# A change to a kernel

A Trainium2 kernel in raw Bass. Each change is traced through the code before it is run; then its result is given, and at the end why.

## The inputs

From the reference program:

~~~python
D_MODEL = 1024
BATCH = 1
SEQ = 512
DEPTH = 2
GRID_W = 64
CTX_LEN = 256
EPS = 1e-6
CONV_K = 3
DN_HEADS = 4
DN_DK = 128
DN_DV = 128
DN_DIRS = 2
DN_CHUNK = 64
ATT_HEADS = 8
ATT_KV_HEADS = 2
ATT_HD = 64
ATT_GROUPS = ATT_HEADS // ATT_KV_HEADS
Q_BLOCK = 128
ROPE_THETA = 10000.0
ROPE_AXIS_DIM = ATT_HD // 2
SC_DIM = D_MODEL
D_FF = 2816
N_EVEN = (DEPTH + 1) // 2
N_ODD = DEPTH // 2
DN_K_W = DN_HEADS * DN_DK
DN_V_W = DN_HEADS * DN_DV
DN_SCAL_W = DN_DIRS * DN_HEADS
ATT_Q_W = ATT_HEADS * ATT_HD
ATT_KV_W = ATT_KV_HEADS * ATT_HD
OFF_DN_K = 0
OFF_DN_V = OFF_DN_K + DN_K_W
OFF_DN_ALPHA = OFF_DN_V + DN_V_W
OFF_DN_BETA = OFF_DN_ALPHA + DN_SCAL_W
OFF_ATT_K = OFF_DN_BETA + DN_SCAL_W
OFF_ATT_V = OFF_ATT_K + ATT_KV_W
KV_COLS = OFF_ATT_V + ATT_KV_W
QO_DN_Q = 0
QO_DN_G = QO_DN_Q + DN_K_W
QO_ATT_Q = QO_DN_G + DN_V_W
Q_COLS = QO_ATT_Q + ATT_Q_W
PROJ_COLS = KV_COLS + Q_COLS
MIX_W = DN_V_W + ATT_Q_W
kernel_name = 'hybrid_deltanet_gqa_shortconv_dit_trunk'
~~~

The reference program's inputs, by name, type and shape:

~~~text
x: float32 [1, 512, 1024]
c: float32 [1, 1024]
ctx: float32 [1, 256, 1024]
c_ctx: float32 [1024]
mod_w: float32 [2, 1024, 6144]
mod_b: float32 [2, 6144]
norm_mix_pre: float32 [2, 1024]
norm_mix_post: float32 [2, 1024]
norm_ffn_pre: float32 [2, 1024]
norm_ffn_post: float32 [2, 1024]
hyb_w_in: float32 [1, 1024, 2832]
hyb_w_out: float32 [1, 1024, 1024]
dn_conv_w: float32 [1, 3, 1536]
dn_a_log: float32 [1, 2, 4]
dn_dt_bias: float32 [1, 2, 4]
dn_out_norm: float32 [1, 128]
att_q_norm: float32 [1, 64]
att_k_norm: float32 [1, 64]
sc_w_in: float32 [1, 1024, 3072]
sc_conv_w: float32 [1, 3, 1024]
sc_w_out: float32 [1, 1024, 1024]
ffn_w_up: float32 [2, 1024, 5632]
ffn_conv_w: float32 [2, 3, 2816]
ffn_w_down: float32 [2, 2816, 1024]
~~~

## The kernel

This version passes the check below. Parts that the changes do not touch are left out, as marked.

~~~python
import numpy as np
from contextlib import ExitStack
import concourse.bass as bass
from concourse import mybir
F32 = mybir.dt.float32
F32R = mybir.dt.float32r
ALU = mybir.AluOpType
ACT = mybir.ActivationFunctionType
AX = mybir.AxisListType
P = 128
D_MODEL, SEQ, CTX = 1024, 512, 256
ALL = CTX + SEQ
# ... lines 13 to 16 left out
HEADS, DK = 4, 128
DIRS = 2
A_HEADS, A_KV, HD = 8, 2, 64
GRID_W, ROPE_THETA = 64, 10000.0
NT = ALL // P
NTC = CTX // P
NL = NT - NTC
# ... lines 24 to 41 left out
def hybrid_trunk(nc, A, out):
    ctx = ExitStack()
    with ctx:
# ... lines 45 to 53 left out
        def view(tile, pat, **k):
            return tile[:, :].rearrange(pat, **k)
# ... lines 56 to 73 left out
        def region(name, cols, at, dt=F32):
            return place(name, cols, dt, R + int(at * K))
# ... lines 76 to 91 left out
        mraw_a = [place(f"mod_raw_a{i}", 16 * P, F32, a0) for i, a0 in
                  enumerate([ring_at + KC * UW * 4 * j for j in range(2, 6)] + [R + j * K for j in (32, 40, 96, 104)])]
# ... lines 94 to 96 left out
        mraw_e = [view(place(f"mod_raw_e{i}", KC * UW, F32, a0), "p (k n) -> p k n", n=UW)
                  for i, a0 in enumerate((tmp_at, R + 73 * K))]
# ... lines 99 to 106 left out
        kT = view(region("kT", HEADS * ALL, 0), "p (h t) -> p h t", t=ALL)
        qT = view(region("qT", HEADS * SEQ, 12), "p (h t) -> p h t", t=SEQ)
        vT = view(region("vT", HEADS * ALL, 20), "p (h t) -> p h t", t=ALL)
        gT = view(region("gT", HEADS * SEQ, 32), "p (h t) -> p h t", t=SEQ)
        aq = view(region("aq", HEADS * SEQ, 40), "p (h t) -> p h t", t=SEQ)
        ak = region("ak", ALL, 48)
        av = region("av", ALL, 51)
        ab = region("ab", ALL, 54)
        nsm = region("item_dev", 96, 57)
        sqt = [region(f"sqt{i}", ALL, 63 + 3 * i) for i in range(2)]
# ... lines 117 to 120 left out
        S = [view(region(f"S{d}", HEADS * P, 65 + 2 * d), "p (h t) -> p h t", t=P) for d in range(2)]
# ... lines 122 to 129 left out
        kd = [heads(region(f"dn_kd{d}", HEADS * P, a0)) for d, a0 in enumerate((55, 62))]
        XT = [[heads(region(f"dn_xt{d}{i}", HEADS * P, a0)) for i, a0 in enumerate(at)] for d, at in enumerate(((71, 73), (81,)))]
        X = [[heads(region(f"dn_x{d}{i}", HEADS * P, a0)) for i, a0 in enumerate(at)] for d, at in enumerate(((75,), (77, 79)))]
# ... lines 133 to 148 left out
        aq_lo = view(region("aq_lo", HEADS * SEQ, 96, F32R), "p (h t) -> p h t", t=SEQ)
        ak_hi = region("ak_hi", ALL, 104, F32R)
# ... lines 151 to 164 stand in the diff
        def bank(b, n=512, o=0):
            return PS[:, b * 512 + o:b * 512 + o + n]
        sems = {}
        def sem(name):
            if name not in sems:
                sems[name] = ctx.enter_context(nc.semaphore(name))
            return sems[name]
# ... lines 172 to 187 left out
        NPAIR, NITEM = HEADS, HEADS * NT
        VALUE_LAG = 2
        MIX_DONE = (3, 4, 5, 6, 1, 2, 7, 8)
        COLUMN_LAG = 4
        HALF = [slice(0, HD), slice(HD, 2 * HD)]
# ... lines 193 to 195 left out
        def mod_block(g, lag):
            i, odd = divmod(g - lag, 2)
# ... lines 198 to 203 stand in the diff
        def slot_of(j):
            if j < LATE:
# ... lines 206 to 241 left out
        C = lambda k, n=1: const[:, k:k + n, :].rearrange("p k n -> p (k n)")
        ident, ones = C(C_ID), C(C_ONE)
# ... lines 244 to 247 left out
        R1C, R2C, SXX, SU, SV = (dev[:, 2 * NL + NL * i:3 * NL + NL * i] for i in range(5))
# ... lines 249 to 261 left out
        def norm_sums(j, q):
            return bank(sum_bank(j, q), NL, NL * q)
        def bc(a, n):
            return a.unsqueeze(2).to_broadcast([a.shape[0], a.shape[1], n])
# ... lines 266 to 275 left out
        def conv_jobs(u):
            if u < 4 or u in (6, 7):
                kind, first = (kT, 0) if u < 2 else (vT, 4) if u < 4 else (qT, 8)
                for stream in ("ctx", "lat") if u < 4 else ("lat",):
                    for r in range(2):
                        hd = 2 * (u % 2) + r
                        cols = slice(0, SEQ) if u > 4 else slice(0, CTX) if stream == "ctx" else slice(CTX, ALL)
                        yield stream, r, kind[:, hd, cols], hyb_bank(u, stream, r), first + hd
        items = ([(kT[:, h, :], ALL) for h in range(HEADS)] + [(qT[:, h, :], SEQ) for h in range(HEADS)]
                 + [(aq[:, h, :], SEQ) for h in range(HEADS)] + [(ak[:, :], ALL)])
# ... lines 286 to 290 left out
        def item_col(e, j):
            return e * NT + j if e < 4 else 4 * NT + (e - 4) * NL + j if e < 8 else 4 * (NT + NL) + 2 * (NL * (e - 8) + j)
        item_cols = [slice(0, 4 * NT), slice(4 * NT, 4 * (NT + NL)), slice(4 * (NT + NL), 4 * (NT + NL) + 8 * NL + 2 * NT)]
        def att_part(l):
            if l < 4:
                return aq[:, l, :], item_col(8 + l, 0), vec[:, 0, V_QN:V_QN + 1]
            cols, j = ((slice(CTX, ALL), NTC), (slice(0, CTX), 0))[l - 4]
            return ak[:, cols], item_col(12, j), vec[:, 0, V_KN:V_KN + 1]
        def rope_tile(l):
            e = ROPE_ORDER[l]
            return aq[:, e, :] if e < 4 else ak[:, CTX:ALL]
# ... lines 302 to 307 left out
        def _(sp):
# ... lines 309 to 317 left out
            def mod_source(j):
                layer, part = divmod(8 + j, MODS // 2)
# ... lines 320 to 326 left out
            def load_mod_pair(j):
# ... lines 328 to 333 left out
                    sp.wait_ge(sem("Z"), 4 * NT)
                elif s == 5:
# ... lines 336 to 342 stand in the diff
            def raw_free(u):
                sp.wait_ge(sem("w_lo"), cnt(u - 1))
# ... lines 345 to 352 left out
            sp.dma_start(alog[:, 0:8], A["dn_a_log"][0].rearrange("d h -> (d h)").unsqueeze(0).to_broadcast([P, 8])).then_inc(sem("gate_in"), 16)
            sp.dma_start(alog[:, 8:16], A["dn_dt_bias"][0].rearrange("d h -> (d h)").unsqueeze(0).to_broadcast([P, 8])).then_inc(sem("gate_in"), 16)
            for u in range(2, 12):
# ... lines 356 to 369 left out
                else:
                    for r in range(2):
                        for a in range(2):
                            o, to = O_AQ + a * 4 * HD + (2 * (u - 10) + r) * HD, r * P + a * HD
                            sp.dma_start(rv[s][:, :, to:to + HD], w_in[:, :, o:o + HD]).then_inc(sem(f"w_raw{s}"), 16)
                for j in early_at(u - 2):
                    load_early(j)
            def load_wout(u):
# ... lines 378 to 381 left out
                for a in range(2):
                    part = w_out[512 + 256 * a:768 + 256 * a, cols]
                    sp.dma_start(rv[s][HD * a:HD * (a + 1), 4:8, :], part.rearrange("(t p) n -> p t n", p=HD)).then_inc(sem(f"w_raw{s}"), 16)
# ... lines 385 to 442 left out
            sp.wait_ge(sem("stored"), 16 * NL)
        @block.tensor
        def _(pe):
            mm, tr = nc.tensor.matmul, nc.tensor.transpose
# ... lines 447 to 464 left out
            def mod_column(b, m, acc):
                mm(bank(b, 1, m), acc, ones[:, 0:1], start=True, stop=True).then_inc(sem("mod_done"), 1)
# ... lines 467 to 499 left out
            tr(bank(6, 2 * KC, P), vrow[cr, 0, :], const[cr, C_ID, cr]).then_inc(sem("cT"), 1)
# ... lines 501 to 597 left out
            def att_rows(l):
# ... lines 599 to 601 left out
                for j in range(t.shape[1] // P):
                    for half in range(2):
                        c = c0 + 2 * j + half
                        i = mm(bank(6, P, j * P)[HD * half:HD * (half + 1)], nsm[:, c:c + 1].to_broadcast([P, HD]),
                               ident, start=True, stop=True)
# ... lines 607 to 690 left out
                    pe.wait_ge(sem("S"), k - 1)
# ... lines 692 to 743 left out
                pe.wait_ge(sem("S"), k - 1)
                gate_rows(k, 4 + k % 2).then_inc(sem("gc"), 1)
            def row_fill(p, j, f):
# ... lines 747 to 749 left out
                else:
                    pe.wait_ge(sem("mx"), maxima(n))
# ... lines 752 to 758 stand in the diff
                        m = mm(bank(2 + half, 384), q[r, p, qs], k[r, ks], start=i == 0, stop=i == 2)
                m.then_inc(sem("sc"), 1)
            def value_turns():
                pe.wait_ge(sem("XF"), 2 * NT)
                for n in range(NT):
                    i = tr(bank(n // 4, P, P * (n % 4)), av[:, n * P:(n + 1) * P], ident)
                i.then_inc(sem("V"), 1)
            def scores_turned(g):
# ... lines 767 to 773 stand in the diff
                    pe.wait_ge(sem("pexp"), g - 1)
                if n == 0:
                    pe.wait_ge(sem("dg"), p + 1)
                ks = slice(n * P, (n + 1) * P)
                for i, (k, q) in enumerate(((ak_hi, aq_hi), (ak_hi, aq_lo), (ak_lo, aq_hi))):
                    for half, r in enumerate(HALF):
                        mm(bank(b + half), k[r, ks], q[r, p, :], start=i == 0, stop=False)
# ... lines 781 to 811 stand in the diff
                mod_column(column_bank(j), column_at(j) + part, slot_tile(j)[:, 0, part * P:(part + 1) * P])
            def head_sums(h):
                pe.wait_ge(sem("osq"), 2 * h + 1)
                for j in range(NL):
                    i = mm(bank(2, 1, 448 + NL * h + j), osq[:, j * P:(j + 1) * P], ones[:, 0:1], start=True, stop=True)
                i.then_inc(sem("osq"), 1)
# ... lines 818 to 824 stand in the diff
                    i = tr(bank(3, P, j * P), odev[:, NL * h + j:NL * h + j + 1].to_broadcast([P, P]), ident)
                i.then_inc(sem("osd"), 1)
# ... lines 827 to 879 left out
            def warm(b, n):
                for i in range(n):
                    mm(bank(b), ident, const[:, C_ID:C_ID + 4, :].rearrange("p k n -> p (k n)"), start=True, stop=True)
            for j in range(2, NL):
                for f in range(2):
                    row_fill(0, j, f)
            for g in range(NITEM + VALUE_LAG):
                p, n = divmod(g, NT)
                fills = p + 1 < NPAIR and n < 4
                if g < NITEM:
# ... lines 890 to 896 left out
                    head_sums(g - 12)
                for j in columns:
# ... lines 899 to 906 stand in the diff
                    mod_part(j, 1)
# ... lines 908 to 918 stand in the diff
            slot = [0]
            def first_pair(b0, U, h_count, b_warm, lag=3):
# ... lines 921 to 940 left out
            def sum_of(src, j, q, first=False, last=False):
                for n in range(NL):
                    i = mm(bank(sum_bank(j, q), 1, NL * q + n), src[:, n * P:(n + 1) * P], ones[:, 0:1],
                           start=first and n == 0, stop=last and n == NL - 1)
# ... lines 945 to 976 left out
            def out_units(u0, j, when):
                b0 = out_base(j)
                for u in range(4):
# ... lines 980 to 982 left out
                    if u == 0:
                        if j:
                            pe.wait_ge(sem("scb"), KC - 2)
# ... lines 986 to 995 stand in the diff
                                hi, lo = tcol(r)(wh, k), tcol(r)(wl, k)
                                mm(bank(b0 + r), hi, mix_hi[:, k, :], start=k == 0, stop=False)
# ... lines 998 to 1002 left out
                    for r in range(2):
# ... lines 1004 to 1008 left out
                            mod_columns(range(SC0 + 3 * t - 6, min(SC0 + 3 * t, PAIRS)))
                        bank_free(j, t)
# ... lines 1011 to 1017 stand in the diff
                            i = last_tile(j, bank(b0 + t % 4), tcol(r), KC, mix_hi, mix_lo, s)
                        i.then_inc(sem("tile"), 1)
            def turn_tile(src, n_done):
# ... lines 1021 to 1023 left out
                for n in range(NL):
                    i = tr(bank(spare(3), P, n * P), src[:, n * P:(n + 1) * P], ident)
                i.then_inc(sem("tg"), 1)
            def turn_last(c):
                pe.wait_ge(sem("yev"), 3 * KC + c + 1)
                for n in range(NL):
                    i = tr(bank(spare(3) + 1 + n // 2, P, 2 * P * (n % 2) + P * (c - TURNED)), y[:, c, n * P:(n + 1) * P], ident)
# ... lines 1031 to 1127 left out
        def _(act):
            def split_hi(u, s):
                act.wait_ge(sem(f"w_raw{s}"), rawcount(u, s))
                act.wait_ge(sem("tile"), cnt(2 * u - 2))
                nc.scalar.activation(whi[s][:, :], raw[s][:, :], ACT.Copy).then_inc(sem("w_hi"), 1)
# ... lines 1133 to 1147 left out
            def mod_copy(n):
                act.wait_ge(sem("mod_a"), KC)
                nc.scalar.activation(mod_row[0:2, n * SEQ:(n + 1) * SEQ], bank(n)[0:2], ACT.Copy).then_inc(sem("mrow"), 1)
# ... lines 1151 to 1160 left out
            for half in range(2):
                act.dma_start(vrow[V_QN:V_QN + 1, 0, half * HD:(half + 1) * HD], A["att_q_norm"]).then_inc(sem("vec_in"), 16)
                act.dma_start(vrow[V_KN:V_KN + 1, 0, half * HD:(half + 1) * HD], A["att_k_norm"]).then_inc(sem("vec_in"), 16)
# ... lines 1164 to 1188 left out
            def group_sd(g):
                act.wait_ge(sem("nst"), ITEM_GROUPS[g][-1] + 1)
                nc.scalar.activation(nsm[:, item_cols[g]], bank(ITEM_BANK[g])[:, item_cols[g]], ACT.Sqrt,
                                     scale=1.0 / HD if g == 2 else 1.0, bias=eps[:, :]).then_inc(sem("nsd"), 1)
            dnw = lambda k, j: vec[:, 2, 12 * k + j:12 * k + j + 1]
            for u in range(U_WOUT):
# ... lines 1195 to 1198 left out
                for stream, r, dst, ps, j in jobs:
# ... lines 1200 to 1203 left out
                    nc.scalar.activation(dst, ps, ACT.Copy, scale=dnw(1, j)).then_inc(sem("cv1"), 1)
# ... lines 1205 to 1254 left out
            def gather(k):
# ... lines 1256 to 1258 left out
                for q in range(P // B32):
                    b = slice(B32 * q, B32 * (q + 1))
                    i = nc.scalar.activation(g[b, m0:m0 + HEADS, :], L[k][b, :, b], ACT.Copy)
                i.then_inc(sem("gat"), 1)
            def operand_hi(i):
                src, hi, _ = split_part(i)
                act.wait_ge(sem("rope"), i + 1)
                nc.scalar.activation(hi, src, ACT.Copy).then_inc(sem("qkh"), 1)
# ... lines 1267 to 1273 left out
            for s in range(NT):
                k = 2 * s
                act.wait_ge(sem("rp"), k + 2)
                nc.scalar.activation(flat(rvb[1]), bank(5), ACT.Copy).then_inc(sem("rv1"), 1)
                act.wait_ge(sem("vnp"), k + 1)
                nc.scalar.activation(flat(vnb[0]), bank(4), ACT.Copy).then_inc(sem("vn0"), 1)
# ... lines 1280 to 1287 left out
                if s == 4:
                    act.wait_ge(sem("ex"), 4 * NT)
                    act.wait_ge(sem("inv"), 6)
                    for i in range(3):
                        operand_hi(i)
                if s == 5:
                    for i in range(3, 5):
# ... lines 1295 to 1308 stand in the diff
                slot = mraw_c[slot_of(j)]
                if half == 0:
                    act.wait_ge(sem(f"mod_in{slot_of(j)}"), landed(j))
                for k in range(4 * half, 4 * half + 4):
# ... lines 1313 to 1328 stand in the diff
                if g == 16:
                    act.wait_ge(sem("osq"), 2 * HEADS)
                    act.wait_ge(sem("mx"), maxima(8 * NPAIR))
                    nc.scalar.activation(odev[:, :], bank(2, HEADS * NL, 448), ACT.Sqrt, scale=1.0 / DK,
# ... lines 1333 to 1341 stand in the diff
                    nc.scalar.activation(osq[:, :], oT[:, g - 11, :], ACT.Square).then_inc(sem("osq"), 1)
                if 19 <= g < 23:
                    act.wait_ge(sem("on"), 2 * (g - 19) + 2)
                    nc.scalar.activation(mix_hi[:, g - 19, :], oT[:, g - 19, :], ACT.Copy).then_inc(sem("on_hi"), 1)
# ... lines 1346 to 1352 stand in the diff
            act.wait_ge(sem("norm_w"), 2)
            def y_squares(j, t):
# ... lines 1355 to 1384 left out
            def ffn(f, U_UP, U_DOWN):
                cw = lambda k, j: vec[:, 3 + f, bass.ds(j + 22 * k, 1)]
                def up_pair(i, par, j0):
# ... lines 1388 to 1391 left out
                    for r in range(2):
                        act.wait_ge(sem("mid"), cnt(tl(r) - 3))
                        nc.scalar.activation(tmp[2 * par + r][:, :], bank(up_base(f, par) + r), ACT.Copy, scale=cw(1, 2 * i + (2 * j0 + r))).then_inc(sem("c1"), 1)
# ... lines 1395 to 1401 left out
                    for r in range(2):
                        act.wait_ge(sem("g_free"), tl(r) + 1)
                        nc.scalar.activation(mid_hi[:, bass.ds(2 * i + (2 * j0 + r), 1), :].rearrange("p c t -> p (c t)"), tmp[2 * par + r][:, :], ACT.Copy).then_inc(sem("ghi"), 1)
# ... lines 1405 to 1426 left out
            def turned(g, dst):
                act.wait_ge(sem("tg"), g + 1)
                nc.scalar.activation(dst, bank(spare(3)).rearrange("p (n t) -> p n t", t=P), ACT.Copy).then_inc(sem("te"), 1)
# ... lines 1430 to 1434 left out
            def cx(i, par, j0):
                tl = lambda r: 2 * i + (2 * j0 + r)
                for part in range(2):
                    act.wait_ge(sem("tile"), 4 * i + (2 * (U_SCIN + 2 * j0 + part) + 2))
                    split_hi(2 * i + (U_SCIN + 2 * j0 + part + 2), part)
                    for r in range(2):
                        if part == 0:
                            act.wait_ge(sem("scv"), cnt(tl(r) - 3))
                            nc.scalar.activation(tmp[2 * par + r][:, :], bank(up_base(1, par) + r), ACT.Copy).then_inc(sem("scc"), 1)
                        else:
                            act.wait_ge(sem("scu"), tl(r) + 1)
                            nc.scalar.activation(cv[:, bass.ds(tl(r), 1), :].rearrange("p c t -> p (c t)"), tmp[2 * par + r][:, :], ACT.Copy, scale=scw(1, tl(r))).then_inc(sem("scv1"), 1)
# ... lines 1447 to 1451 left out
            def gate_b(i):
                for s in range(2):
                    act.wait_ge(sem("tile"), 4 * i + (2 * (U_SCIN + 8 + s) + 2))
                    split_hi(2 * i + (U_SCIN + 8 + s + 2), s)
                    for r in range(2):
                        t = 4 * i + (2 * s + r)
                        act.wait_ge(sem("scb"), t + 1)
                        nc.scalar.activation(mix_hi[:, bass.ds(t, 1), :].rearrange("p c t -> p (c t)"), tmp[2 * s + r][:, :], ACT.Copy).then_inc(sem("mhi"), 1)
# ... lines 1460 to 1466 left out
        def _(dve):
# ... lines 1468 to 1471 left out
            def rstd(idx, n):
                dve.wait_ge(sem("sd"), idx + 1)
                cols = slice(NL * idx, NL * idx + n // P)
                V.reciprocal(dev[:, cols], dev[:, cols]).then_inc(sem("rstd"), 1)
            def apply_pre(hb, X, t4, row, n, pre, shift, hi, lo):
                def low(c):
                    dve.wait_ge(sem("h_hi"), KC * hb + c + 1)
                    V.scalar_tensor_tensor(out=lo[:, c, :], in0=t4[c % 2][:, 0:n], scalar=shift(c),
                                               in1=f32(hi[:, c, :]), op0=ALU.add, op1=ALU.subtract).then_inc(sem("h"), 1)
# ... lines 1481 to 1509 left out
            V.tensor_tensor(modv[:, 0, 0:16, :], bank(0, 32).rearrange("p (m w) -> p m w", w=2),
                            bc(vec[:, 1, 0:16], 2), ALU.add).then_inc(sem("modv"), 1)
# ... lines 1512 to 1522 left out
            def recip(g):
                dve.wait_ge(sem("nsd"), g + 1)
                V.reciprocal(nsm[:, item_cols[g]], nsm[:, item_cols[g]]).then_inc(sem("nrc"), 1)
# ... lines 1526 to 1532 left out
            for u in range(U_WOUT):
# ... lines 1534 to 1536 left out
                for stream in ("ctx", "lat"):
                    mine = [j for j in jobs if j[0] == stream]
                    for _, r, dst, ps, j in mine:
                        dve.wait_ge(sem("cv1"), cnt(n1 + 2 - r if stream == "ctx" else n1 + 1))
                        n = dst.shape[1]
                        V.scalar_tensor_tensor(out=dst[:, 1:n], in0=ps[:, 0:n - 1], scalar=dnw(0, j), in1=dst[:, 1:n],
                                                   op0=ALU.mult, op1=ALU.add).then_inc(sem("cv2"), 1)
                        n1 += 1
                    for _, r, dst, ps, j in mine:
                        dve.wait_ge(sem("cv2"), n2 + 1)
                        n = dst.shape[1]
                        V.scalar_tensor_tensor(out=dst[:, 0:n - 1], in0=ps[:, 1:n], scalar=dnw(2, j),
                                                   in1=dst[:, 0:n - 1], op0=ALU.mult, op1=ALU.add).then_inc(sem("ev"), 1)
                        n2 += 1
                if not jobs:
                    for e in EVENTS:
# ... lines 1553 to 1556 left out
                        ps = hyb_bank(*e)
# ... lines 1558 to 1563 left out
                        elif u == 5:
                            dst, ps = ab[0:16, cols], ps[0:16]
# ... lines 1566 to 1569 left out
                        V.tensor_copy(dst, ps).then_inc(sem("ev"), 1)
                early_products(u)
                if u == 8:
# ... lines 1573 to 1576 left out
                    V.tensor_tensor(smallv[:, 7], abt[:, :, 0:8], bh(alog[:, 8:16], NT), ALU.add).then_inc(sem("z"), 1)
# ... lines 1578 to 1581 left out
                if u == 9:
                    dve.wait_ge(sem("gate_v"), 1)
                    dve.wait_ge(sem("gate_a"), 4)
                    V.tensor_tensor(smallv[:, 5], smallv[:, 5], smallv[:, 6], ALU.add).then_inc(sem("gate_v"), 1)
# ... lines 1586 to 1590 left out
            sums = bank(5, 192).rearrange("p (j n c) -> p j n c", j=3, c=8)[:, :, 0:NT]
# ... lines 1592 to 1596 left out
            V.tensor_tensor(smallv[:, 4], sums[:, 2], smallv[:, 2], ALU.subtract).then_inc(sem("gcv"), 1)
            V.tensor_copy(smallv[:, 5], sums[:, 2]).then_inc(sem("gcv"), 1)
# ... lines 1599 to 1608 left out
            def vec_part(l, m, n, b, at):
                V.tensor_tensor(modv[:, l, m:m + n, 0], bank(b, n, at), vec[:, 1, MODS * l + m:MODS * l + m + n],
                                ALU.add).then_inc(sem("modv"), 1)
# ... lines 1612 to 1624 left out
            def rope(l):
# ... lines 1626 to 1631 left out
                if 1 <= l <= 5:
                    dve.wait_ge(sem("shuf"), 2 * l)
                    dve.wait_ge(sem("rcos"), l)
                    V.tensor_tensor(rope_tile(l - 1), rope_tile(l - 1), tmp[(l - 1) % 4][:, :], ALU.add).then_inc(sem("rope"), 1)
# ... lines 1636 to 1642 left out
            def gathered(g):
                dve.wait_ge(sem("gat"), 2 * GROUP * (g + 1))
                dve.wait_ge(sem("unit"), 2)
                V.transpose(fin[g][:, :], gat[g][:, :]).then_inc(sem("inv"), 1)
            def eliminate(g, j):
# ... lines 1648 to 1650 left out
                if j == 0:
                    dve.wait_ge(sem("inv"), 3 * g + 1)
# ... lines 1653 to 1655 left out
                V.tensor_tensor(p, x[:, 0:j + 1, j:j + 1].to_broadcast(shape),
                                f[:, j, j + 1:B32].unsqueeze(1).to_broadcast(shape), ALU.mult).then_inc(sem("elim"), 1)
                dve.wait_ge(sem("elim"), 2 * ((B32 - 1) * g + j) + 1)
                V.tensor_tensor(x[:, 0:j + 1, j + 1:B32], x[:, 0:j + 1, j + 1:B32], p, ALU.subtract).then_inc(sem("elim"), 1)
            def inverted(g):
                dve.wait_ge(sem("elim"), 2 * (B32 - 1) * (g + 1))
                V.transpose(fin[g][:, :], tinv[:, :].rearrange("p (c i) -> p i c", i=B32)).then_inc(sem("inv"), 1)
                V.transpose(gat[g][:, :], tinv[:, :]).then_inc(sem("inv"), 1)
            def masked(k, level):
                d = k % 2
                dve.wait_ge(sem("Z"), z_count(k // 2, level, d))
                if level == 0:
# ... lines 1668 to 1670 left out
                    V.tensor_tensor(all_high32(zs[d]), bank(2 * d + 1, 2 * P).rearrange("p (h r x) -> p h r x", h=HEADS, r=2),
                                    mask.unsqueeze(1).to_broadcast([P, HEADS, 2, B32]), ALU.mult).then_inc(sem("zs"), 1)
# ... lines 1673 to 1675 left out
            def joined(k):
                d = k % 2
                dve.wait_ge(sem("dT"), 2 * k + 1)
                V.tensor_tensor(all_high32(XT_of(k)), all_high32(XT_of(k)), bank(2 * d + 1, 2 * P).rearrange("p (h r x) -> p h r x", h=HEADS, r=2), ALU.add).then_inc(sem("Xa"), 1)
                dve.wait_ge(sem("dT"), 2 * k + 2)
                V.tensor_tensor(all_low32(X_of(k)), all_low32(X_of(k)), bank(2 * d, 2 * P).rearrange("p (h r x) -> p h r x", h=HEADS, r=2), ALU.add).then_inc(sem("Xa"), 1)
# ... lines 1682 to 1716 left out
                    dve.wait_ge(sem("S"), k - 1)
# ... lines 1718 to 1721 left out
                i.then_inc(sem("S"), 1)
# ... lines 1723 to 1834 left out
            def late_adds(j):
                t, n = slot_tile(j), late_sums(j) - 3
                dve.wait_ge(sem("mod_prod"), j - EARLY // 2 + 1)
                V.tensor_tensor(t[:, 0:4, :], t[:, 0:4, :], t[:, 4:8, :], ALU.add).then_inc(sem("late"), 1)
                dve.wait_ge(sem("late"), n + 1)
                V.tensor_tensor(t[:, 0:2, :], t[:, 0:2, :], t[:, 2:4, :], ALU.add).then_inc(sem("late"), 1)
# ... lines 1841 to 1843 left out
                V.tensor_tensor(sums_tile(j), t[:, 0, :], t[:, 1, :], ALU.add).then_inc(sem("late"), 1)
            for j in range(2, NL):
# ... lines 1846 to 1862 stand in the diff
            def gated(h):
                dve.wait_ge(sem("osd"), h + 3)
                V.scalar_tensor_tensor(out=oT[:, h, :], in0=oT[:, h, :], scalar=vec[:, 0, V_DNOUT:V_DNOUT + 1],
                                       in1=bank(3), op0=ALU.mult, op1=ALU.mult).then_inc(sem("on"), 1)
                dve.wait_ge(sem("on"), 2 * h + 1)
                V.tensor_tensor(oT[:, h, :], oT[:, h, :], gT[:, h, :], ALU.mult).then_inc(sem("on"), 1)
# ... lines 1869 to 1872 left out
            for g in range(NITEM):
                p, n = divmod(g, NT)
# ... lines 1875 to 1881 stand in the diff
                    if n == 3:
                        row_peak(p + 1)
                if p and n == 4:
                    inverse_sums(p - 1)
                if g == 17:
                    dve.wait_ge(sem("osd"), 1)
                    V.reciprocal(odev[:, :], odev[:, :]).then_inc(sem("osd"), 1)
                if p and n == 5:
                    heads_normed(p - 1)
                if 18 <= g < 22:
# ... lines 1892 to 1897 stand in the diff
            inverse_sums(3)
            heads_normed(3)
# ... lines 1900 to 1902 left out
            def y_tile(j, t):
# ... lines 1904 to 1909 left out
                if j < 3 and 1 <= t < ACC:
                    dve.wait_ge(sem("xz"), xz_count(j, t))
                    V.tensor_tensor(tmp[3][:, :], tmp[3][:, :], qx[t % 2][:, :], ALU.add).then_inc(sem("xz"), 1)
# ... lines 1913 to 1921 left out
            def boundary(j, u, pre, hb, shift):
                dve.wait_ge(sem("sd"), 2 * j + 3)
                V.reciprocal(R1C, R1C).then_inc(sem("rstd"), 1)
# ... lines 1925 to 1928 left out
                V.scalar_tensor_tensor(out=SV, in0=norm_sums(j, 2), scalar=2.0, in1=SU, op0=ALU.mult, op1=ALU.add).then_inc(sem("bs"), 1)
# ... lines 1930 to 1934 left out
                V.tensor_tensor(SXX, SXX, SU, ALU.add).then_inc(sem("bs"), 1)
# ... lines 1936 to 1938 left out
                V.reciprocal(R2C, R2C).then_inc(sem("rstd"), 1)
# ... lines 1940 to 1944 left out
                def low(c):
                    dve.wait_ge(sem("h_hi"), KC * hb + c + 1)
                    V.scalar_tensor_tensor(out=h_lo[:, c, :], in0=tmp[c % 2][:, :], scalar=shift(c),
                                           in1=f32(h_hi[:, c, :]), op0=ALU.add, op1=ALU.subtract).then_inc(sem("h"), 1)
                scaled(0)
                for c in range(KC):
# ... lines 1951 to 1953 left out
                    V.tensor_tensor(x[:, c, :], x[:, c, :], y[:, c, :], ALU.add).then_inc(sem("x_new"), 1)
# ... lines 1955 to 1963 left out
            def last_boundary():
                dve.wait_ge(sem("sd"), 9)
                V.reciprocal(R1C, R1C).then_inc(sem("rstd"), 1)
# ... lines 1967 to 1970 left out
                for n in range(NL):
                    V.scalar_tensor_tensor(out=xT[:, n, w:], in0=bank(spare(3) + 1 + n // 2, 2 * P, 2 * P * (n % 2)),
                                           scalar=R1C[:, n:n + 1], in1=xT[:, n, w:], op0=ALU.mult, op1=ALU.add)
                    V.scalar_tensor_tensor(out=xT[:, n, 0:w], in0=zT[:, n, 0:w], scalar=R1C[:, n:n + 1],
                                           in1=xT[:, n, 0:w], op0=ALU.mult, op1=ALU.add).then_inc(sem("out_ev"), 1)
            def conv(src, acc, w, name, count, last):
                for r in range(2):
                    V.scalar_tensor_tensor(out=acc(r)[:, 1:SEQ], in0=src(r)[:, 0:SEQ - 1], scalar=w(0, r),
                                               in1=acc(r)[:, 1:SEQ], op0=ALU.mult, op1=ALU.add).then_inc(sem(name), 1)
                for r in range(2):
                    dve.wait_ge(sem(name), count(r))
                    V.scalar_tensor_tensor(out=acc(r)[:, 0:SEQ - 1], in0=src(r)[:, 1:SEQ], scalar=w(2, r),
                                               in1=acc(r)[:, 0:SEQ - 1], op0=ALU.mult, op1=ALU.add).then_inc(sem(last), 1)
# ... lines 1984 to 2066 left out
        def _(pool):
            G = nc.gpsimd
# ... lines 2069 to 2078 left out
            def mod_add(n, dst, a, b):
                if n % 3:
                    pool.wait_ge(sem("mod_acc"), n)
                G.tensor_tensor(dst, a, b, ALU.add).then_inc(sem("mod_acc"), 1)
# ... lines 2083 to 2097 left out
            def unit_blocks():
                G.memset(tinv[:, :], 0.0).then_inc(sem("unit"), 1)
            def unit_diagonal(g):
                pool.wait_ge(sem("unit"), 2 * g + 5)
                G.memset(tinv[:, 0:B32 * B32:B32 + 1], 1.0).then_inc(sem("unit"), 1)
            def scaled(k):
                d, n = k % 2, CHUNK_ORDER[k % 2][k // 2]
                pool.wait_ge(sem("M"), k + 1)
                G.tensor_tensor(L[k][:, :, :], L[k][:, :, :], bc(smallv[:, 1, n, 4 * d:4 * d + 4], P), ALU.mult).then_inc(sem("Lb"), 1)
            def expand(dst, src, k):
# ... lines 2108 to 2111 left out
                G.tensor_tensor(dst[:, :, :].rearrange("p h (q j) -> p h q j", j=B32), a, mask, ALU.mult).then_inc(sem("ex"), 1)
            def expand_turned(k):
                g = k // (2 * GROUP)
                pool.wait_ge(sem("inv"), 3 * g + 2)
# ... lines 2116 to 2121 left out
            def expand_plain(k):
                g = k // (2 * GROUP)
                pool.wait_ge(sem("inv"), 3 * g + 3)
# ... lines 2125 to 2129 left out
            def operand_lo(i):
                src, hi, lo = split_part(i)
                pool.wait_ge(sem("qkh"), i + 1)
                G.tensor_tensor(lo, src, f32(hi), ALU.subtract).then_inc(sem("qk"), 1)
            pool.wait_ge(sem("dn_ready"), 1)
            for g in range(2):
                G.memset(gat[g][:, :].rearrange("p (j m) -> p j m", m=B32)[:, :, 2 * GROUP * HEADS:], 0.0).then_inc(sem("unit"), 1)
            for d in range(2):
                G.memset(zs[d][:, :, :], 0.0).then_inc(sem("unit"), 1)
# ... lines 2139 to 2148 left out
            for s in range(-1, NT):
                k = 2 * s
                for e in (k, k + 1):
                    if e >= 4:
                        pool.wait_ge(sem("QB"), e - 3)
                        G.tensor_tensor(tb[e % 2][:, :, :], tb[e % 2][:, :, :], bh(C(C_TRI + e % 2), HEADS), ALU.mult).then_inc(sem("intra"), 1)
                if s + 2 < NT:
                    expand_turned(k + 4)
                if 0 <= s < 5:
                    pool.wait_ge(sem("shuf"), 2 * s + 1)
                    G.tensor_tensor(rope_tile(s), rope_tile(s), cosT[:, :], ALU.mult).then_inc(sem("rcos"), 1)
                if 0 <= s < NT - 1:
                    for e in (k + 2, k + 3):
# ... lines 2162 to 2164 left out
                        G.tensor_tensor(kg[e % 2][:, :, :], kT[:, :, tok], qg[e % 2][:, :, :], ALU.mult).then_inc(sem("kg"), 1)
# ... lines 2166 to 2169 left out
                if 1 <= s < NT - 1:
                    for e in (k + 2, k + 3):
                        n = CHUNK_ORDER[e % 2][s + 1] - NTC
                        G.tensor_tensor(qg[e % 2][:, :, :], qg[e % 2][:, :, :], qT[:, :, n * P:(n + 1) * P], ALU.mult).then_inc(sem("qg"), 1)
                if s == 4:
# ... lines 2175 to 2178 left out
                    pool.wait_ge(sem("inv"), 6)
                    G.memset(f32(one_r)[:, :], 1.0).then_inc(sem("vset"), 1)
            for i in range(2, 5):
                operand_lo(i)
# ... lines 2183 to 2191 stand in the diff
                    pool.wait_ge(sem("st"), NT * (p - 1))
                m = peak[:, 8 * (p % 2):8 * (p % 2) + 8]
                G.tensor_tensor(diag[p % 2][:, :].rearrange("p (j t) -> p j t", t=HD), bh(fold[:, :], 8), bc(m, HD),
# ... lines 2195 to 2201 stand in the diff
                    peak_diag(g // NT + 1)
                for j in mod_block(g, 1):
                    mod_parts(j)
            for j in range(4):
                for t in range(1, ACC):
# ... lines 2207 to 2210 left out
                    G.tensor_tensor(a[:, :], a[:, :], q[t % 2][:, :], ALU.add).then_inc(sem("ya"), 1)
                    if j < 3:
                        pool.wait_ge(sem("zsq"), KC * j + t + 1)
                        G.tensor_tensor(acc_z[:, :], acc_z[:, :], qz[t % 2][:, :], ALU.add).then_inc(sem("ya"), 1)
def constants():
# ... lines 2216 to 2225 left out
    c[:, C_BLK] = r // HD == q // HD
    t = np.arange(SEQ)
    inv = (np.float32(ROPE_THETA) ** (-np.arange(0, HD // 2, 2, dtype=np.float32) / np.float32(HD // 2))).astype(np.float32)
    ang = np.concatenate([(t // GRID_W).astype(np.float32)[:, None] * inv, (t % GRID_W).astype(np.float32)[:, None] * inv], 1)
    pair = (i % HD) // 2
# ... lines 2231 to 2248 left out
~~~

## The check

Each version is built for the chip and then run in the instruction-level simulator with its race detector on. The run must end, and the outputs must be finite and agree with the reference within bounds. A version can fail by a data race, a semaphore race, a deadlock, NaN or inf, wrong values, a read of memory that it has not written, or a refusal by the build. The simulator fills memory that was never written with NaN and refuses most reads of bytes that still belong to an earlier tile.

## Change 1, to the kernel above

~~~diff
--- before.py
+++ after.py
@@ -151,14 +151,13 @@
         ak_lo = region("ak_lo", ALL, 58, F32R)
         top = region("att_top", 2 * 16, 107)
         peak = region("att_peak", 2 * 8, 107.125)
-        isum = region("att_isum", 8, 107.1875)
         one_r = region("one_r", P, 107.5, F32R)
         prob = [region(f"prob{i}", 2 * SEQ, 62 + 4 * i) for i in range(4)]
         diag = [region(f"peak_diag{i}", SEQ, 40 + 2 * i, F32R) for i in range(2)]
         fold = region("neg_fold", HD, 44)
-        V1 = [view(region(f"V1{i}", NT * P, 116 + 3 * i), "p (n t) -> p n t", t=P) for i in range(2)]
-        att_o = region("att_o", SEQ, 48)
-        att_s = region("att_s", SEQ, 50)
+        Vt = view(region("Vt", NT * P, 116), "p (n t) -> p n t", t=P)
+        psum = [region(f"prob_sum{i}", 2 * SEQ, 78 + 4 * i) for i in range(2)]
+        att_r = region("att_r", SEQ, 50)
         att_n = region("att_n", SEQ, 52)
         osq = region("o_square", SEQ, 86)
         PS = ctx.enter_context(nc.psum_tensor("ps", [P, 8 * 512], F32))
@@ -198,6 +197,8 @@
             return [ATT0 + i] if odd and 0 <= i < LATE - ATT0 else []
         def maxima(fills):
             return 2 * fills + (fills - 1) // 8
+        def sums_added(g):
+            return (NT - 1) * (g // NT) + g % NT
         def fills_before(g):
             p, n = divmod(g, NT)
             return 8 * min(p + 1, NPAIR) + (2 * min(n, 4) if p + 1 < NPAIR else 0)
@@ -336,7 +337,7 @@
                     sp.wait_ge(sem("o"), 8)
                     sp.wait_ge(sem("S"), 2 * NT - 2)
                 if j == LATE:
-                    sp.wait_ge(sem("pv"), 2 * NITEM)
+                    sp.wait_ge(sem("pv"), NITEM)
                 if j == SC0:
                     sp.wait_ge(sem("tile"), 2 * U_SCIN)
                 sp.dma_start(slot_tile(j)[:, :, :], mod_source(j)).then_inc(sem(f"mod_in{s}"), 16)
@@ -752,7 +753,7 @@
                 if f == 0:
                     pe.wait_ge(sem("qk"), p + 2)
                 if p == 3 and j == f == 0:
-                    pe.wait_ge(sem("hn"), 4)
+                    pe.wait_ge(sem("hn"), 2)
                 qs, ks = slice(j * P, (j + 1) * P), slice(384 * f, 384 * (f + 1))
                 for i, (q, k) in enumerate(((aq_hi, ak_hi), (aq_lo, ak_hi), (aq_hi, ak_lo))):
                     for half, r in enumerate(HALF):
@@ -767,7 +768,7 @@
                 p, n = divmod(g, NT)
                 b = 4 * (g % 2)
                 if g == 0:
-                    pe.wait_ge(sem("V"), 3)
+                    pe.wait_ge(sem("V"), 2)
                     pe.wait_ge(sem("oe"), 8)
                     pe.wait_ge(sem("vset"), 1)
                 if g >= 2:
@@ -781,31 +782,24 @@
                 for half, r in enumerate(HALF):
                     m = mm(bank(b + half), one_r[r, :], diag[p % 2][r, :], start=False, stop=True)
                 m.then_inc(sem("st"), 1)
-            def values(g, half):
+            def values(g):
                 p, n = divmod(g, NT)
                 pe.wait_ge(sem("pexp"), g + 1)
-                if g == 0:
-                    pe.wait_ge(sem("vset"), 3)
-                if n == 0 and p:
-                    pe.wait_ge(sem("ov"), 4 * (p - 1) + 2 * half + 2)
-                mm(bank(6 + half), V1[half][:, n, :], prob[g % 4][:, half * SEQ:(half + 1) * SEQ], start=n == 0,
-                   stop=n == NT - 1).then_inc(sem("pv"), 1)
-            def sums_turned(p):
-                pe.wait_ge(sem("ov"), 4 * (p + 1))
+                if n == 0 and p >= 2:
+                    pe.wait_ge(sem("hn"), 3 * (p - 1))
+                for half, r in enumerate(HALF):
+                    i = mm(bank(6 + p % 2)[r], Vt[:, n, r], prob[g % 4][:, half * SEQ:(half + 1) * SEQ],
+                           start=n == 0, stop=n == NT - 1)
+                i.then_inc(sem("pv"), 1)
+            def sums_spread(p):
+                pe.wait_ge(sem("ps"), (NT - 1) * (p + 1))
                 pe.wait_ge(sem("mx"), maxima(8 * min(p + 3, NPAIR)))
+                if p:
+                    pe.wait_ge(sem("hn"), 3 * p - 1)
                 if p == 2:
                     pe.wait_ge(sem("on"), 7)
-                if p == 3:
-                    pe.wait_ge(sem("hn"), 12)
-                for j in range(NL):
-                    i = tr(bank(3, P, j * P), att_s[:, j * P:(j + 1) * P], ident)
-                i.then_inc(sem("hn"), 1)
-            def inverse_rows(p):
-                pe.wait_ge(sem("hn"), 4 * p + 2)
-                for j in range(NL):
-                    for half, r in enumerate(HALF):
-                        c = 2 * j + half
-                        i = mm(bank(3, P, j * P)[r], isum[:, c:c + 1].to_broadcast([P, HD]), ident, start=True, stop=True)
+                for half, r in enumerate(HALF):
+                    i = mm(bank(3)[r], ones[:, r], psum[p % 2][:, half * SEQ:(half + 1) * SEQ], start=True, stop=True)
                 i.then_inc(sem("hn"), 1)
             def mod_part(j, part):
                 pe.wait_ge(sem("mod_acc"), acc_c(j))
@@ -818,7 +812,7 @@
             def head_rows(h):
                 if h == 0:
                     pe.wait_ge(sem("osd"), 2)
-                    pe.wait_ge(sem("hn"), 8)
+                    pe.wait_ge(sem("hn"), 5)
                 else:
                     pe.wait_ge(sem("on"), 2 * h - 1)
                 for j in range(NL):
@@ -899,8 +893,6 @@
                     mod_part(j, 0)
                 if fills:
                     row_fill(p + 1, n, 0)
-                if g >= VALUE_LAG:
-                    values(g - VALUE_LAG, 0)
                 if fills:
                     pe.wait_ge(sem("mx"), maxima(fills_before(g) + 1))
                 for j in columns:
@@ -908,11 +900,9 @@
                 if fills:
                     row_fill(p + 1, n, 1)
                 if g >= VALUE_LAG:
-                    values(g - VALUE_LAG, 1)
+                    values(g - VALUE_LAG)
                 if p in (1, 2, 3) and n == 4:
-                    sums_turned(p - 1)
-                if p in (1, 2, 3) and n == 5:
-                    inverse_rows(p - 1)
+                    sums_spread(p - 1)
                 if 18 <= g < 22:
                     head_rows(g - 18)
             tcol = lambda r: (lambda w, k: w[slot[0]][:, k, r * P:(r + 1) * P])
@@ -986,10 +976,8 @@
                         else:
                             pe.wait_ge(sem("pexp"), NITEM)
                         for k in range(KC):
-                            if j == 0 and k == 3:
-                                sums_turned(3)
-                            if j == 0 and k == 5:
-                                inverse_rows(3)
+                            if j == 0 and k == 1:
+                                sums_spread(3)
                             ready, count = when(k)
                             pe.wait_ge(sem(ready), count)
                             for r in range(2):
@@ -1011,7 +999,7 @@
                         if j == 0 and t == 2:
                             pe.wait_ge(sem("modv"), 4)
                         if j == 0 and t == 3:
-                            pe.wait_ge(sem("hn"), 4 * NPAIR)
+                            pe.wait_ge(sem("hn"), 3 * NPAIR)
                         if t < KC - 1:
                             i = mm3(bank(b0 + t % 4), tcol(r), KC, mix_hi, mix_lo, s)
                         else:
@@ -1295,14 +1283,13 @@
                         operand_hi(i)
             act.wait_ge(sem("V"), 1)
             act.wait_ge(sem("rp"), 2 * NT)
-            for half, r in enumerate(HALF):
-                nc.scalar.activation(V1[half][:, :, r], bank(0, ALL).rearrange("p (n t) -> p n t", t=P)[:, :, r],
-                                     ACT.Copy).then_inc(sem("V"), 1)
+            nc.scalar.activation(Vt[:, :, :].rearrange("p n t -> p (n t)"), bank(0, ALL), ACT.Copy).then_inc(sem("V"), 1)
             act.wait_ge(sem("oe"), 8)
             def exponentials(g):
                 act.wait_ge(sem("st"), g + 1)
                 if g >= 4:
-                    act.wait_ge(sem("pv"), 2 * (g - 3))
+                    act.wait_ge(sem("pv"), g - 3)
+                    act.wait_ge(sem("ps"), sums_added(g - 4) if (g - 4) % NT else sums_added(g - 3))
                 nc.scalar.activation(prob[g % 4][:, :], bank(4 * (g % 2), 2 * SEQ), ACT.Exp,
                                      scale=HD ** -0.5).then_inc(sem("pexp"), 1)
             def mod_products(j, half):
@@ -1313,16 +1300,8 @@
                     i = nc.scalar.activation(slot[:, k, :], slot[:, k, :], ACT.Copy, scale=cvec[:, k, 0:1])
                 if half:
                     i.then_inc(sem("mod_prod"), 1)
-            def heads_out(p):
-                if p:
-                    act.wait_ge(sem("hn"), 4 * p)
-                for half, r in enumerate(HALF):
-                    act.wait_ge(sem("pv"), 2 * (NT * p + NT - 1) + half + 1)
-                    nc.scalar.activation(att_o[r, :], bank(6 + half)[r], ACT.Copy).then_inc(sem("ov"), 1)
-                    q = HALF[1 - half]
-                    nc.scalar.activation(att_s[q, :], bank(6 + half)[q], ACT.Copy).then_inc(sem("ov"), 1)
             def head_hi(p):
-                act.wait_ge(sem("hn"), 4 * (p + 1))
+                act.wait_ge(sem("hn"), 3 * (p + 1))
                 nc.scalar.activation(mix_hi[:, HEADS + p, :], att_n[:, :], ACT.Copy).then_inc(sem("ahh"), 1)
             for g in range(NITEM):
                 exponentials(g)
@@ -1333,9 +1312,7 @@
                                          bias=eps[:, :]).then_inc(sem("osd"), 1)
                 for j, half in mod_half(g):
                     mod_products(j, half)
-                if g in (7, 13, 19):
-                    heads_out(g // NT - 1)
-                if g in (12, 18):
+                if g in (13, 19):
                     head_hi(g // NT - 2)
                 if 11 <= g < 15:
                     act.wait_ge(sem("osq"), 2 * (g - 11))
@@ -1346,7 +1323,6 @@
             act.wait_ge(sem("mix0"), HEADS + 2)
             split_hi(U_WOUT, 0)
             head_hi(2)
-            heads_out(3)
             act.wait_ge(sem("mod_done"), 2 * LATE)
             split_hi(U_WOUT + 1, 1)
             head_hi(3)
@@ -1846,17 +1822,28 @@
                 for f in range(2):
                     row_max(0, j, f)
             row_peak(0)
+            def probability_sums(g):
+                p, n = divmod(g, NT)
+                if n == 0:
+                    return
+                dve.wait_ge(sem("pexp"), g + 1)
+                if n == 1:
+                    if p >= 2:
+                        dve.wait_ge(sem("hn"), 3 * (p - 2) + 1)
+                    a = prob[(g - 1) % 4]
+                else:
+                    dve.wait_ge(sem("ps"), sums_added(g) - 1)
+                    a = psum[p % 2]
+                V.tensor_tensor(psum[p % 2][:, :], a[:, :], prob[g % 4][:, :], ALU.add).then_inc(sem("ps"), 1)
             def inverse_sums(p):
-                dve.wait_ge(sem("hn"), 4 * p + 1)
-                sums = bank(3).rearrange("p (j h t) -> p j h t", h=2, t=HD)
-                inv = isum[:, :].rearrange("p (j h) -> p j h", h=2)
-                V.reciprocal(inv[:, :, 0], sums[:, :, 1, 0])
-                V.reciprocal(inv[:, :, 1], sums[:, :, 0, 0]).then_inc(sem("hn"), 1)
+                dve.wait_ge(sem("hn"), 3 * p + 1)
+                V.reciprocal(att_r[:, :], bank(3)).then_inc(sem("hn"), 1)
             def heads_normed(p):
-                dve.wait_ge(sem("hn"), 4 * p + 3)
+                dve.wait_ge(sem("hn"), 3 * p + 2)
+                dve.wait_ge(sem("pv"), NT * (p + 1))
                 if p:
                     dve.wait_ge(sem("ahh"), p)
-                V.tensor_tensor(att_n[:, :], att_o[:, :], bank(3), ALU.mult).then_inc(sem("hn"), 1)
+                V.tensor_tensor(att_n[:, :], att_r[:, :], bank(6 + p % 2), ALU.mult).then_inc(sem("hn"), 1)
             def heads_lo(p):
                 dve.wait_ge(sem("ahh"), p + 1)
                 V.tensor_tensor(mix_lo[:, HEADS + p, :], att_n[:, :], f32(mix_hi[:, HEADS + p, :]), ALU.subtract).then_inc(sem("mix0"), 1)
@@ -1875,7 +1862,9 @@
                 fills = p + 1 < NPAIR and n < 4
                 if fills:
                     row_max(p + 1, n, 0)
-                if g in (12, 18):
+                if g:
+                    probability_sums(g - 1)
+                if g in (14, 20):
                     heads_lo(p - 2)
                 if fills:
                     row_max(p + 1, n, 1)
@@ -1892,6 +1881,7 @@
                     gated(g - 18)
                 if 20 <= g:
                     gated_lo(g - 20)
+            probability_sums(NITEM - 1)
             dve.wait_ge(sem("mod_done"), 2 * (ATT0 + 8))
             split_lo(U_WOUT, 0)
             heads_lo(2)
@@ -2183,9 +2173,6 @@
             pool.wait_ge(sem("rp"), 2 * NT)
             pool.wait_ge(sem("kd"), 2 * NT)
             pool.wait_ge(sem("Sp"), 2 * NT - 2)
-            for half in range(2):
-                r = HALF[1 - half]
-                G.memset(V1[half][:, :, r], 1.0).then_inc(sem("vset"), 1)
             def peak_diag(p):
                 pool.wait_ge(sem("mx"), 17 * (p + 1))
                 if p >= 2:
@@ -2195,7 +2182,7 @@
                                 ALU.mult).then_inc(sem("dg"), 1)
             pool.wait_ge(sem("qk"), 5)
             G.tensor_tensor(fold[:, :], const[:, C_NEG, 0:HD], const[:, C_NEG, HD:P], ALU.add).then_inc(sem("vset"), 1)
-            pool.wait_ge(sem("vset"), 4)
+            pool.wait_ge(sem("vset"), 2)
             peak_diag(0)
             for g in range(NITEM):
                 if g % NT == 4 and g < NITEM - 2:
~~~

### Trace

1. The hunks, in order.
   - Regions: `isum`, `V1`, `att_o`, `att_s` go. `Vt` sits at 116 (NT*P*4 = 3 KiB), `psum[0..1]` at 78 and 82 (4 KiB each), `att_r` at 50.
   - `sums_added(g)` is new, counting 5 per pair.
   - SP: the `LATE` wait becomes pv >= NITEM.
   - PE: hn and V thresholds are renumbered. `values(g)` writes two partition halves of bank 6+p%2. `sums_spread` replaces `sums_turned` and `inverse_rows`.
   - ACT: one V copy, new prob waits (pv, ps); `heads_out` goes.
   - DVE: `probability_sums` is new; `inverse_sums`, `heads_normed` and the `heads_lo` timing change.
   - Pool: two memsets go, and vset drops to 2.

2. Does `psum` overlap live buffers? prob is at 62 + 4i: 62-66, 66-70, 70-74, 74-78. psum takes 78-82 and 82-86, and osq starts at 86 with 2 KiB. The printed delta-phase tenants of 78-86 are `dn_x` at 77 and 79 and `dn_xt` at 81. The first psum write needs pexp >= 2, which needs st, and `scores_turned(0)` waits oe >= 8 and vset >= 1, after the delta outputs. `mod_raw_e` at R+73K has size KC*UW*4, an early load. mraw_a at 32, 40, 96 and 104 does not reach 78. The slots of `mraw_c` are in left-out lines. The earlier version left 78-86 unnamed in this phase on the printed lines, so a tenant there cannot be confirmed or excluded.

3. vset. Pool increments it on the `one_r` memset (1) and on `fold` (2). `peak_diag(0)` waits 2, so both are done. PE waits vset >= 1 for one_r, and `dg` covers fold. Could fold's increment alone meet PE's 1? Pool issues fold after `qk` >= 5. Pool completes its work in its queue, and the previous code had the same two increments with memsets between. PE's first `diag` use waits dg >= 1, and that follows vset >= 2, so the matmuls with one_r are covered as well.

4. V. `value_turns` increments to 1 and the ACT copy to 2; PE waits 2. `bank(0, ALL)` is 768 columns across banks 0-1, which is legal for ACT. Vt is F32, and prob is F32 with `region`'s default. The output is [64, 512] at partition 0 or 64, lhsT is Vt[:, n, r] of [128, 64]. This gives column tiles 0 and 64, as in the passing `inverse_rows`.

5. Accumulation in `values`. At n = 0 half 0 starts partitions 0-63 of the bank, and half 1 starts 64-127. The Trainium skill's PSUM page says a `first_mm` clears bits only in the quadrants written, so the second start does not harm the first. The two halves accumulate separately in different quadrants.

6. Bank 6/7 conflicts with scores. `scores_turned` uses b = 4*(g%2): banks 0-1 and 4-5. Row fills use 2-3. Values use 6 or 7. mod columns use `column_bank(j)`, which is left out. Earlier both 6 and 7 held value groups, so columns are elsewhere unless drawn in bank 2, as head sums are.

7. hn counts. Per pair: `sums_spread` +1 (3p+1), `inverse_sums` +1 (3p+2), `heads_normed` +1 (3p+3). Spread(p) must wait for bank 3 free of the reciprocal: p=1 waits hn >= 2 = 3p-1. p=2 waits 5. p=3 waits 8. Reuse of bank 6 by pair 2 waits hn >= 3, which is norm 0; pair 3 waits 6. These match. Row fills of pair 3 wait hn >= 2 = reciprocal of pair 0: the fill p=3 happens in g 12-15, after spread(0) at g=10. Fills for p=2 happen in g 6-9, before spread(0). Spread(1) at g=16 comes after the pair-3 fills (ended g=15), and waits mx maxima(8*4)=32 fills. Spread(0) waits maxima(24): fills of pairs 0-2 end at g=9. Closed.

8. `head_rows(0)` at g=18 uses bank 3, waiting hn >= 5: the reciprocal of pair 1, spread at 16. `sums_spread(2)` at g=22 waits on >= 7, the first multiply of head 3, which reads bank 3. `on` >= 7 with 2h+1: h=3 gives its first multiply as 7. `inverse_sums(1)` on DVE runs at p=3, n=4, which is loop g=22, since `if p and n == 4: inverse_sums(p - 1)` has p=2 at g=16 → inverse_sums(1). Good; p=3 at g=22 → inverse_sums(2). Order fits.

9. ps counts. For g with n >= 1, the increment brings ps to 5p + n = sums_added(g). n=2 waits sums_added(g)-1 = 5p+1, the previous sum. n=1 needs no ps wait, except psum reuse at p >= 2: hn >= 3(p-2)+1, the spread of that pair. `exponentials(g)` overwrites prob of g-4: waits pv >= g-3 and ps. For (g-4)%NT = 0 the reader is the sum at g-3, sums_added(g-3) = 5p+1. For g-4 = 5: 5. Also prob n=1's sum reads n=0's buffer; covered. Could ps for an earlier count be met by different increments? One engine's in-order increments, so the count is unique.

10. Deadlock walk over pair boundaries. DVE at loop g runs `probability_sums(g-1)` between row_max calls. `exponentials(g)` needs ps of g-4 or g-3, which DVE issues at loop g-3 or g-2. DVE loop g row_max(p+1, n, 0) needs PE fill at g, which follows scores_turned(g), which waits pexp >= g-1. DVE at loop g-2 needs pexp g-2. No cycle there. PE spread(0) at g=10 waits ps >= 5, which is sum 5, at DVE loop 6, needing pexp 6. Fine. `heads_normed(0)` at DVE g=11 (n=5) waits pv >= 6, values(5) at PE g=7. `values(12)` at PE g=14 waits hn >= 3. DVE at g=11 does not depend on PE past 10. Fine. `head_hi(0)` on ACT at g=13 waits hn 3, and DVE loop 11 needs probability_sums(10): pexp 11. Fine. `heads_lo(0)` at DVE g=14, p=2: index 0, ahh >= 1 is at ACT g=13 after exponentials(13). ACT's 13 needs ps of 9, sums_added(9)=8, DVE loop 10. Fine. `heads_normed(1)` at DVE g=17 waits ahh >= 1, but also `heads_lo(0)` reads att_n at 14 on DVE earlier. That read is ordered before the write at 17 by the wait of `heads_normed(1)` on hn >= 5, the increment of `inverse_sums(1)`, which DVE issues at 16, after the read. `heads_lo(2)` after the loop precedes heads_normed(3). heads_normed(2) at g=23 follows heads_lo(1) at g=20: ahh >= 2 at ACT g=19, before that exponentials(19). Fine.

11. The tail. ACT: `head_hi(2)` waits hn >= 9, norm 2, at DVE g=23. DVE then runs probability_sums(23), split_lo, heads_lo(2), inverse_sums(3). PE: values(23) is issued at g=25, then `out_units` with `sums_spread(3)` at k == 1 waits ps >= 20 and hn >= 8. ps = 20 is before DVE's mod_done wait. PE's k = 1 spread comes before the k = 1 `ready` wait. Then `mm(bank(b0 + r))` with bank 3: `out_base(0)` is left out; the previous tail also wrote bank 3 there, and t == 3 waits hn >= 12. That wait holds bank 3 until norm 3 in the old code. The new norm 3 also reads bank 7, 6+3%2, where the old tail had ACT read 6 and 7. If b0 is 0, tiles use 0-3 and not 7; lines left out include `bank_free` and y sums, with `sum_bank(j, q)` perhaps among banks 4-7. Norm 3 is ordered before t=3 in PE by the hn wait, so only t = 0-2 could reach bank 7 early.

12. `sums_spread` operands: ones[:, r] as [128, 64] lhsT, F32; psum F32; output bank(3)[r]. Each row of half gets the sum for that half, matching the rows in bank 6+p%2. `heads_normed` has one PSUM input. `inverse_sums` reads one PSUM tensor. att_r is rewritten at pair p+1 after norm p read it, in DVE order with several ops between. For p, `inverse_sums(p)` waits hn >= 3p+1, which includes norm p-1. Closed. att_r write before norm read: hn 3p+2. Closed.

13. att_r at 50-52 and att_n at 52-54 lie where att_s and att_n lay. SP's `LATE` wait pv >= 24 is all of values. Slots that reuse prob space would now also be read by the last sums: probability_sums(23) reads prob[3] and psum[1], and spread(3) reads psum[1] later. What LATE slots cover is left out; pv >= 24 does not itself order DVE's last sum. Later split of prob space relies on unseen lines, and `pexp` >= NITEM at line 987 is a printed PE wait for another bank.

14. Forecast. The counts of hn, ps, pv, V and vset agree, and no wait cycle was found. The riskiest accesses are psum at 78-86 against unseen tenants, and the last sum against the `LATE` loads guarded by pv >= 24; no printed line shows an overlap. For values into bank 6+p%2 the hn >= 3*(p-1) wait closes the reuse. A pass is the likelier result, with a race the main alternative.

Verdict before the run: it passes the check (chance of passing: 70 in 100).

### Result

The version failed with a data race.

~~~text
RaceCondition: Single-core race (core 0)
WRITE(mod_raw_f0_110) without proper synchronization with prior op READ(prob2_190) which is DVE instruction #569, but this WRITE is only synchronized with DVE instructions through #564. The current op is SDMA packets on HWDGE queue of SP (qSPDynamicHW) engines 0,1,2,3,4,5,6,7,8,9,10,11,12,13,14,15 (#65 on engine 0).
Prior Instruction I-10057 : DVE TensorTensor wait:S[ps]>=18 out=[dt.float32@prob_sum1_197_set:[[1024, 128], [1, 1024]]] in=[dt.float32@prob_sum1_197_set:[[1024, 128], [1, 1024]], dt.float32@prob2_190_set:[[1024, 128], [1, 1024]]] op=AluOpType.add  update:S[ps]++1
Current Instruction I-308 :  SP DMACopy wait:S[pv]>=24 out=[dt.float32@mod_raw_f0_110_set:[[2048, 128], [256, 8], [1, 256]]] in=[dt.float32@in_mod_w_set+6293248:[[6144, 128], [786432, 8], [1, 256]]] queue=qSPDynamicHW mode=Copy oob_is_err=True cce_op=AluOpType.bypass single_packet=False ant_dge_precooked=True  update:S[mod_in1]+=16
~~~

## Trying a fix

Step 13 found the gap. The DMA's `pv` >= 24 proves the value matmuls finished, not DVE #569, which adds `prob2` after `ps` >= 18; ordering reaches only #564. `hn` >= 10 supplies sum 23 through `ps` >= 20, and also covers `sums_spread(3)`'s read of `psum[1]`.

~~~diff
--- before.py
+++ after.py
@@ -339,4 +339,5 @@
                 if j == LATE:
                     sp.wait_ge(sem("pv"), NITEM)
+                    sp.wait_ge(sem("hn"), 3 * NPAIR - 2)
                 if j == SC0:
                     sp.wait_ge(sem("tile"), 2 * U_SCIN)
~~~

Count 10 needs `sums_spread(3)`, which itself waits `ps` >= 20, so every read of `prob` and `psum` precedes the late loads. Increments 11 and 12 follow it. The new risk is a cycle: if SP issues the first output weights after `LATE`, on left-out lines, PE never reaches `k == 1`. Bank 7, read by the last norm, could hide another race. Those weights are likely loaded earlier, so a pass is favoured. Chance of passing: 72 in 100.

The patched version passed the check.

The run confirms that the added wait orders the late load after the sums, and that it closes no cycle in this program; the patched version was not run on a chip. It cures the fault. The forecast's guess about where the output weights are loaded rested on left-out lines. The `LATE` load, and SP work behind it, now waits for `sums_spread(3)`. Whether any late slot covers `psum[1]` is not shown.

## Why change 1 failed

The overwriter of a buffer must be ordered after every reader, directly or through other waits; the message and the code give this rule. Before the change only the `values` matmuls read `prob`, so `pv` counted every reader. A chip can be harmed too: the Trainium skill's architecture page says that engines synchronize only through semaphores, and calls unsynced concurrent access a real hazard. The harm itself was not run.

The trace in hindsight. Step 13 reached the place: "pv >= 24 does not itself order DVE's last sum". It then set it aside because "What LATE slots cover is left out", and step 14 weighed it as "no printed line shows an overlap".

The printed wait held evidence. `pv` counts only `values` matmuls, and DMA cannot touch PSUM, so an SP wait for the last of them most likely protects SBUF operands: `prob` or the V tile. The change gave `prob` a new DVE reader, which should have moved the forecast to a race.

Step 13 also named only the last sum; the reported read, of `prob2` after `ps` >= 18, is the sum at g = 22. `exponentials(23)` asks for no more than `sums_added(19)` = 16, and the `on` waits carry DVE order only through `gated(3)`, so three sums are open: g = 21, 22 and 23.

Step 8 places `inverse_sums(1)` at "loop g=22" before correcting itself to 16. Step 3's order claim for the two Pool increments rests on no cited rule, and the operands of the matmuls with `one_r` do not need it: as the step itself ends, `dg` >= 1 follows the wait on `vset` >= 2.

To carry over. When a change adds a reader to a recycled buffer, check that every overwriter, DMA loads included, is ordered after the new reader, directly or through other waits; a count of the old reader's semaphore alone may not do it.
